# A change to a kernel

A Trainium2 kernel in Tile for eight cores. Each change is traced through the code before it is run; then its result is given, and at the end why.

## The inputs

From the reference program:

~~~python
D_MODEL = 1024
BATCH = 1
SEQ = 256
DEPTH = 2
POOL_WINDOWS = (2, 4, 8, 16)
N_POOL_GROUPS = 4
POOL_GROUP_DIM = 64
POOL_WIDTH = N_POOL_GROUPS * POOL_GROUP_DIM
DIFF_HEADS = 6
DIFF_HEAD_DIM = 64
DIFF_V_DIM = 2 * DIFF_HEAD_DIM
DIFF_QK = 2 * DIFF_HEADS * DIFF_HEAD_DIM
DIFF_WIDTH = DIFF_HEADS * DIFF_V_DIM
DIFF_QBLOCK = 128
CONV_CH = 256
CONV_WIDTH = 31
MOBA_HEADS = 6
MOBA_HEAD_DIM = 128
MOBA_WIDTH = MOBA_HEADS * MOBA_HEAD_DIM
MOBA_BLOCK = 256
MOBA_TOPK = 3
MOBA_QCHUNK = 16
MIX_WIDTH = POOL_WIDTH + DIFF_WIDTH
AB_IN = POOL_WIDTH + 2 * DIFF_QK + DIFF_WIDTH
CD_IN = 2 * CONV_CH + 3 * MOBA_WIDTH
D_FF = -(-8 * D_MODEL // (3 * 256)) * 256
N_AB = (DEPTH + 1) // 2
N_CD = DEPTH // 2
EPS = 1e-6
NEG = -1e30
kernel_name = "hybrid_pool_diffattn_conformer_moba_trunk"
_drawn_inputs = setup_float32
def setup_float32(seed: int = 0) -> dict:
    key = jax.random.key(0)
    ks = jax.random.split(key, 20)
    f32 = jnp.float32
    def nrm(k, shape, s):
        return jax.random.normal(k, shape, f32) * s
    return {
        "x": nrm(ks[0], (BATCH, SEQ, D_MODEL), 1.0),
        "norm_mix_g": 1.0 + nrm(ks[1], (DEPTH, D_MODEL), 0.02),
        "norm_ffn_g": 1.0 + nrm(ks[2], (DEPTH, D_MODEL), 0.02),
        "norm_final_g": 1.0 + nrm(ks[3], (D_MODEL,), 0.02),
        "ab_w_in": nrm(ks[4], (N_AB, D_MODEL, AB_IN), D_MODEL ** -0.5),
        "ab_w_out": nrm(ks[5], (N_AB, MIX_WIDTH, D_MODEL), MIX_WIDTH ** -0.5),
        "pool_w": nrm(ks[6], (N_AB, N_POOL_GROUPS, POOL_GROUP_DIM, POOL_GROUP_DIM), POOL_GROUP_DIM ** -0.5),
        "pool_scale": 1.0 + nrm(ks[7], (N_AB, POOL_WIDTH), 0.02),
        "diff_lambda": nrm(ks[8], (N_AB, 4, DIFF_HEAD_DIM), 0.1),
        "diff_subln_g": 1.0 + nrm(ks[9], (N_AB, DIFF_V_DIM), 0.02),
        "cd_w_in": nrm(ks[10], (N_CD, D_MODEL, CD_IN), D_MODEL ** -0.5),
        "cd_w_out": nrm(ks[11], (N_CD, MIX_WIDTH, D_MODEL), MIX_WIDTH ** -0.5),
        "conv_w": nrm(ks[12], (N_CD, CONV_WIDTH, CONV_CH), CONV_WIDTH ** -0.5),
        "conv_b": nrm(ks[13], (N_CD, CONV_CH), 0.02),
        "conv_ln_g": 1.0 + nrm(ks[14], (N_CD, CONV_CH), 0.02),
        "conv_ln_b": nrm(ks[15], (N_CD, CONV_CH), 0.02),
        "ffn_w_gate": nrm(ks[16], (DEPTH, D_MODEL, D_FF), D_MODEL ** -0.5),
        "ffn_w_up": nrm(ks[17], (DEPTH, D_MODEL, D_FF), D_MODEL ** -0.5),
        "ffn_w_down": nrm(ks[18], (DEPTH, D_FF, D_MODEL), D_FF ** -0.5),
    }
def setup_float32(seed=0):
    import zlib
    import numpy as np
    out = dict(_drawn_inputs(seed))
    spreads = {}
    factors = {'norm_ffn_g': 3.253,
     'norm_final_g': 3.013,
     'pool_scale': 7.182,
     'diff_subln_g': 3.933,
     'conv_b': 5.781,
     'conv_ln_g': 8.0,
     'conv_ln_b': 8.0}
    for name, (base, spread) in spreads.items():
        noise = np.random.default_rng([zlib.crc32(name.encode()), seed]).standard_normal(out[name].shape)
        drawn = base * np.exp(spread * noise) if base else spread * noise
        out[name] = __import__('jax').numpy.asarray(drawn.astype(out[name].dtype))
    for name, factor in factors.items():
        out[name] = (out[name] * factor).astype(out[name].dtype)
    return out
def setup_inputs():
    return {k: jnp.asarray(v).astype(jnp.bfloat16) for k, v in setup_float32(0).items()}
~~~

## The kernel

This version passes the check below.

~~~python
import heapq
import numpy as np
import ml_dtypes
import concourse.bass as bass
from concourse import mybir
AF = mybir.ActivationFunctionType
ALU = mybir.AluOpType
AX = mybir.AxisListType
BF = mybir.dt.bfloat16
F32 = mybir.dt.float32
ALL = ("core_a", "core_b", "hbm")
EPS = 1e-6
WINDOWS = (2, 4, 8, 16)
def input_shard_spec():
    return {
        "ab_w_out": (None, None, ALL),
        "cd_w_out": (None, None, ALL),
        "ffn_w_gate": (None, None, ALL),
        "ffn_w_up": (None, None, ALL),
        "ffn_w_down": (None, ALL, None),
    }
def _bf(a):
    return np.ascontiguousarray(a.astype(ml_dtypes.bfloat16))
def _consts():
    i = np.arange(128)
    ident = np.eye(128, dtype=np.float32)
    mask = np.where(i[None, :] <= i[:, None], 0.0, -1e30).astype(np.float32)
    c1 = _bf(np.concatenate([ident, mask], axis=1))
    bands = []
    s, t = i[:, None], i[None, :]
    for w in WINDOWS:
        inside = ((t - s) >= 0) & ((t - s) < w)
        first = np.where(inside, 1.0 / np.minimum(t + 1, w), 0.0) - ident
        own = np.where(inside, 1.0 / w, 0.0) - ident
        prev = np.where((t + 128 - s) < w, 1.0 / w, 0.0)
        bands += [first, own, prev]
    cband = _bf(np.concatenate(bands, axis=1))
    wide = np.zeros((128, 15 * 128), np.float32)
    wide[:, 7 * 128:8 * 128] = ident
    sel = np.zeros((128, 8, 128), np.float32)
    for p in range(128):
        for c in range(8):
            sel[p, c, (p % 16) * 8 + c] = 1.0
    same = (i[:, None] // 8 == i[None, :] // 8).astype(np.float32)
    spread = (np.arange(8)[:, None] == (i[None, :] % 8)).astype(np.float32)
    return dict(c1=c1, cband=cband, wide=_bf(wide), sel=_bf(sel.reshape(128, 1024)),
                same=np.ascontiguousarray(same), spread=_bf(spread))
HOP, LAND, LATER = 0.13, 2.4, 0.15
LAM = 8.4
START = (3.5, 4.3)
WIN0, WIN0P = (6.5, 7.5), (9.0, 9.8)
DIAG = 10.5
AT = {"y0": (20.0, 22.8), "h0": (0, 0), "r0": (0, 0), "n0": (0, 0),
      "y1": (0, 0), "h1": (0, 0), "r1": (0, 0)}
def kernel(tc, ins, outs):
    nc = tc.nc
    groups = [list(range(8))]
    pid = nc.partition_id()
    cst = {k: nc.inline_tensor(v, name="cst_" + k) for k, v in _consts().items()}
    x = ins["x"][0]
    out = outs[0][0]
    from contextlib import ExitStack
    with ExitStack() as es:
        pool = es.enter_context(tc.sbuf_pool(name="sbuf", bufs=1))
        pa = es.enter_context(tc.psum_pool(name="pacc", bufs=2))
        p1 = es.enter_context(tc.psum_pool(name="pone", bufs=1))
        names = ["y0", "h0", "r0", "n0", "y1", "h1", "o"]
        land = {(n, X): pool.tile([128, 8, 128], BF, name=f"l_{n}_{X}") for n in names for X in (0, 1)}
        for X in (0, 1):
            land["r1", X] = pool.tile([128, 1024], BF, name=f"l_r1_{X}")
            for n in ("h0", "n0", "h1"):
                land[n + "s", X] = pool.tile([128, 8, 1], F32, name=f"l_{n}s_{X}")
        land["first", 0] = pool.tile([128, 8, 1], F32, name="l_first")
        xt = [pool.tile([128, 1024], BF, name=f"x{X}") for X in (0, 1)]
        c1 = pool.tile([128, 256], BF, name="c1")
        vr = pool.tile([8, 128], BF, name="vr")
        nc.sync.dma_start(out=xt[0][:], in_=x[0:128, :])
        nc.scalar.dma_start(out=vr[:], in_=ins["norm_mix_g"][0].rearrange("(k p) -> k p", p=128))
        nc.scalar.dma_start(out=c1[:], in_=cst["c1"][:, :])
        nc.sync.dma_start(out=xt[1][:], in_=x[128:256, :])
        keys = list(land)
        with tc.collective(replica_groups=groups, shared_outs=[land[k][:] for k in keys], sems=len(keys)) as cc:
            sem = dict(zip(keys, cc.sems))
            order = {mybir.EngineType.PE, mybir.EngineType.Activation, mybir.EngineType.DVE, mybir.EngineType.Pool,
                     mybir.EngineType.SP}
            def prog(role):
                with tc.manual_schedule(engines=order):
                    _role(nc, cc, sem, land, pool, pa, p1, ins, cst, xt, c1, vr, x, out, pid, role)
            with tc.If(pid >= 2) as a0:
                prog(2)
            with a0.Else():
                with tc.If(pid == 0) as a1:
                    prog(0)
                with a1.Else():
                    prog(1)
class _Clock:
    def __init__(self):
        self.now, self.last, self.free, self.sent = 0.0, None, {}, {}
        self.pe = self.fill = None
        self.share = 0.0
    def op(self, eng, dur):
        ready = self.now if eng == self.last else self.now + HOP
        gap = ready - self.free.get(eng, 0.0)
        if eng is self.pe and gap > 0.6 and self.fill:
            for _ in range(min(int(gap * self.share / 0.25), 8)):
                self.fill()
        self.now = max(ready, self.free.get(eng, 0.0)) + dur
        self.free[eng] = self.now
        self.last = eng
    def run(self, streams):
        heap = [(t, i, g) for i, (t, g) in enumerate(streams)]
        heapq.heapify(heap)
        while heap:
            t, i, g = heapq.heappop(heap)
            self.now, self.last = t - LATER * (i == 1), None
            try:
                d = next(g)
            except StopIteration:
                continue
            t = self.now
            if d is not None:
                t = max(t, self.sent.get(d, 0.0) + LAND, AT.get(d[0], (0, 0))[d[1]]) if len(d) == 2 else max(t, d[0])
            heapq.heappush(heap, (t + LATER * (i == 1), i, g))
class _Timed:
    def __init__(self, clock, eng, base, per):
        self.clock, self.eng, self.base, self.per = clock, eng, base, per
    def __getattr__(self, name):
        call = getattr(self.eng, name)
        def timed(out, *args, **kw):
            n = 1
            for d in out.shape[1:]:
                n *= d
            dur = self.base + self.per * n
            if kw.get("op") == ALU.pow:
                dur = 0.5
            if kw.get("accum_out") is not None:
                dur += 0.09
            self.clock.op(self.eng, dur)
            return call(out, *args, **kw)
        return timed
def _role(nc, cc, sem, land, pool, pa, p1, ins, cst, xt, c1, vr, x, out, pid, role):
    attn = role == 2
    ck = _Clock()
    PE = _Timed(ck, nc.tensor, 0.005, 0.00048)
    mm, T = PE.matmul, PE.transpose
    ck.pe = nc.tensor
    ck.share = 0.5 if attn else 0.0
    ck.free[nc.tensor] = 1.6 if attn else 8.7
    act = _Timed(ck, nc.scalar, 0.06, 0.00085).activation
    V = _Timed(ck, nc.vector, 0.065, 0.00115)
    G = _Timed(ck, nc.gpsimd, 0.05, 0.0024)
    nc.scalar.preload_act_table_set("exp_and_others")
    def sb(shape, dtype, name):
        return pool.tile(shape, dtype, name=name)
    def acc(X):
        return pa.tile([128, 512], F32, name=f"acc{X}")
    def tr(X):
        return pa.tile([128, 1024], BF, name=f"acc{X}")
    def st(X):
        return p1.tile([128, 512], F32, name=f"st{X}")
    idle = p1.tile([128, 512], F32, name="idle")
    ident, mask = c1[:, 0:128], c1[:, 128:256]
    def own(src):
        return src[:, bass.ds(pid * 128, 128)] if attn else src[:, role * 128:(role + 1) * 128]
    def ld(dst, src):
        nc.sync.dma_start(out=dst, in_=src)
    def rows(src, k0, k1):
        return src[k0 * 128:k1 * 128, :].rearrange("(k p) f -> p k f", p=128)
    w0, w1 = ins["ab_w_in"][0], ins["cd_w_in"][0]
    NW0 = 384 if attn else 128
    NW1 = 384 if attn else 512
    win = [sb([128, 8, NW0], BF, "win0"), sb([128, 8, NW1], BF, "win1")]
    def load_win(l, k0, k1, js=(0, 1, 2)):
        w = (w0, w1)[l]
        if not attn:
            ld(win[l][:, k0:k1, :], rows(w[:, role * 128:(role + 1) * 128] if l == 0 else w[:, 0:512], k0, k1))
            return
        base = (256, 512)[l]
        for j in js:
            ld(win[l][:, k0:k1, j * 128:(j + 1) * 128], rows(w[:, bass.ds(pid * 128 + (base + j * 768 - 256), 128)], k0, k1))
    wo = [sb([128, 8, 128], BF, f"wo{l}") for l in (0, 1)]
    wg = [sb([128, 8, 352], BF, f"wg{l}") for l in (0, 1)]
    wu = [sb([128, 8, 352], BF, f"wu{l}") for l in (0, 1)]
    wd = [sb([128, 3, 1024], BF, f"wd{l}") for l in (0, 1)]
    def load_wo(l):
        for k in (0, 4):
            ld(wo[l][:, k:k + 4, :], rows(ins[("ab_w_out", "cd_w_out")[l]][0], k, k + 4))
    def load_gu(t, name, l, k0, k1, step):
        for k in range(k0, k1, step):
            ld(t[l][:, k:k + step, :], rows(ins[name][l], k, k + step))
    def load_wd(l):
        d = ins["ffn_w_down"][l]
        ld(wd[l][:, 0, :], d[0:128, :])
        ld(wd[l][:, 1, :], d[128:256, :])
        ld(wd[l][0:96, 2, :], d[256:352, :])
    NV = 4 if attn else 74
    if attn:
        load_win(0, 0, 4, (0, 1))
        load_win(0, 4, 8, (0, 1))
        load_win(0, 0, 8, (2,))
    else:
        load_win(0, 0, 4)
        load_win(0, 4, 8)
    vr2 = sb([NV, 128], BF, "vr2")
    if attn:
        lam_r = sb([128, 256], BF, "lam_r")
        ld(lam_r[:], ins["diff_lambda"][0].flatten().partition_broadcast(128))
    else:
        bands = sb([128, 2, 3, 128], BF, "bands")
        ld(bands[:], cst["cband"][:, role * 768:(role + 1) * 768].rearrange("p (g k t) -> p g k t", g=2, k=3))
        pw = sb([128, 128], BF, "pw")
        G.memset(pw[:], 0.0)
        for g in (0, 1):
            ld(pw[g * 64:(g + 1) * 64, g * 64:(g + 1) * 64], ins["pool_w"][0, 2 * role + g])
        for r0, n in ((4, "pool_scale"), (6, "conv_b"), (8, "conv_ln_g"), (10, "conv_ln_b")):
            ld(vr2[r0:r0 + 2, :], ins[n][:, :].rearrange("a (k p) -> (a k) p", p=128))
        ld(vr2[12:74, :], ins["conv_w"][0].rearrange("a (k p) -> (a k) p", p=128))
    ld(vr2[0:1, :], own(ins["norm_ffn_g"][0:1, :]))
    ld(vr2[1:2, :], own(ins["norm_mix_g"][1:2, :]))
    ld(vr2[2:3, :], own(ins["norm_ffn_g"][1:2, :]))
    ld(vr2[3:4, :], ins["diff_subln_g"][:, :])
    xc = sb([128, 2, 128], BF, "xc")
    ld(xc[:], (x[:, bass.ds(pid * 128, 128)] if attn else x[:, role * 128:(role + 1) * 128]).rearrange("(k p) f -> p k f", p=128))
    load_wo(0)
    load_gu(wg, "ffn_w_gate", 0, 0, 8, 4)
    load_gu(wu, "ffn_w_up", 0, 0, 8, 4)
    load_wd(0)
    er = sb([128, 1024], BF, "er")
    sel = sb([128, 8, 128], BF, "sel")
    same = sb([128, 128], F32, "same")
    spread = sb([8, 128], BF, "spread")
    g8 = sb([8, 128], BF, "g8")
    ld(spread[:], cst["spread"][:, :])
    ld(g8[:], ins["norm_final_g"][:].rearrange("(c f) -> c f", f=128))
    gates = []
    def gate(t):
        g = sb([1, 8], t.dtype, f"gate{len(gates)}")
        gates.append(g)
        ld(g[:], t[0:1, 0:8])
    def load_parts():
        for k in range(0, 8, 4):
            for j in range(3) if attn else (0,):
                load_win(1, k, k + 4, (j,))
                yield
        for t, n in ((wo, "cd_w_out"), (wg, "ffn_w_gate"), (wu, "ffn_w_up")):
            for k in range(0, 8, 4):
                ld(t[1][:, k:k + 4, :], rows(ins[n][1 if n[0] == "f" else 0], k, k + 4))
                yield
        d = ins["ffn_w_down"][1]
        for k in (0, 1):
            ld(wd[1][:, k, :], d[k * 128:(k + 1) * 128, :])
            yield
        ld(wd[1][0:96, 2, :], d[256:352, :])
        yield
        wide = cst["wide"]
        ld(er[:], wide[:, bass.ds(896 - pid * 128, 1024)] if attn else wide[:, 896 - role * 128:1920 - role * 128])
        yield
        ld(same[:], cst["same"][:, :])
        ld(sel[:], cst["sel"][:, :].rearrange("p (c m) -> p c m", c=8))
        yield
    parts = load_parts()
    def loads(t, n):
        gate(t)
        for _ in range(n):
            next(parts, None)
    ones = sb([128, 128], BF, "ones")
    V.memset(ones[:], 1.0)
    mhalf = sb([128, 1], F32, "mhalf")
    V.memset(mhalf[:], -0.5)
    identf = sb([128, 128], F32, "identf")
    vec = sb([128, 8], F32, "vec")
    vec2 = sb([128, NV], F32, "vec2")
    gf = sb([128, 128], F32, "gf")
    h = [sb([128, 128], F32, f"h{X}") for X in (0, 1)]
    if attn:
        qz = [sb([128, 2, 128], BF, f"qz{X}") for X in (0, 1)]
        for X in (0, 1):
            V.memset(qz[X][:], 0.0)
        gsub = sb([128, 1], F32, "gsub")
        nlam = sb([128, 1], F32, "nlam")
    else:
        diag = sb([128, 62, 128], BF, "diag")
        wh = sb([128, 62], BF, "wh")
        centre = sb([128, 2, 128], BF, "centre")
        onesf = sb([128, 128], F32, "onesf")
        lnh = sb([128, 4], F32, "lnh")
        V.memset(onesf[:], 1.0)
        V.memset(centre[:, 1, :], -1.0 / 256)
    def send(key, src, **pat):
        ck.sent[key] = ck.now
        inc = cc.remote_dma_broadcast_einops(land[key][:], src, remote_sem=sem[key], **pat)
        cc.wait_inc(sem[key], inc, acquire=[land[key][:]])
    def gather(n, X, src):
        send((n, X), src, repeat="R p f -> S p R f")
    frow = sb([128, 512], BF, "frow")
    G.memset(frow[:], 1.0)
    def fill():
        nc.tensor.matmul(idle[:], ones[:], frow[:], start=True, stop=True)
    ck.fill = fill
    gather("first", 0, mhalf[:, 0:1])
    def powh(m, tag):
        yield
        r = sb([128, 1], F32, tag)
        G.tensor_tensor(r[:], m, mhalf[:], op=ALU.pow)
        yield
        return r
    def setup():
        vp = tr(0)
        T(vp[:, 0:8], vr[:], ident[0:8, 0:8])
        V.tensor_copy(vec[:], vp[:, 0:8])
        V.tensor_copy(identf[:], ident)
        if attn:
            yield (LAM,)
            lp = sb([128, 2, 64], F32, "lp")
            lr = lam_r[:].rearrange("p (a b c) -> p a b c", a=2, b=2)
            V.tensor_tensor(lp[:], lr[:, :, 0, :], lr[:, :, 1, :], op=ALU.mult)
            ls = sb([128, 2], F32, "ls")
            V.tensor_reduce(ls[:], lp[:], axis=AX.X, op=ALU.add)
            le = sb([128, 2], F32, "le")
            act(le[:], ls[:], AF.Exp)
            V.scalar_tensor_tensor(nlam[:], le[:, 1:2], -0.2, le[:, 0:1], op0=ALU.add, op1=ALU.subtract)
    def setup2(X):
        vp = tr(X)
        T(vp[:, 0:NV], vr2[:], ident[0:NV, 0:NV])
        V.tensor_copy(vec2[:], vp[:, 0:NV])
        yield
        for i in (0, 1):
            xcp = tr(X)
            T(xcp[:, 0:128], xc[:, i, :], ident)
            act(h[i][:], xcp[:, 0:128], AF.Copy)
        if attn:
            V.tensor_scalar(gsub[:], vec2[:, 3:4], 0.8, None, op0=ALU.mult)
            return
        V.tensor_scalar(wh[:], vec2[:, 12:74], 0.5, None, op0=ALU.mult)
        V.tensor_scalar(centre[:, 0, :], ident, -1.0 / 256, None, op0=ALU.add)
        V.tensor_scalar(lnh[:], vec2[:, 8:12], 0.5, None, op0=ALU.mult)
    ready = []
    def diags():
        while not ready:
            yield (ck.now + 0.5,)
        def some(eng, j, n):
            eng.tensor_tensor(diag[:, j:j + n, :], ident.unsqueeze(1).to_broadcast([128, n, 128]),
                              wh[:, j:j + n].unsqueeze(2).to_broadcast([128, n, 128]), op=ALU.mult)
        for i in range(13):
            t = ck.now
            some(G, 36 + 2 * i, 2)
            if i < 12:
                ck.now = t
                some(V, 3 * i, 3)
            yield
    def gains():
        gp = acc(1)
        mm(gp[:, 0:128], spread[:], g8[:], start=True, stop=True)
        act(gf[:], gp[:, 0:128], AF.Copy)
        yield
    kT, vS, qTs = [None, None], [None, None], [None, None]
    xT, uS = [None, None], [None, None]
    hb = {}
    first = ((64, 0), (0, 64))
    def publish(n, X, p, col, last=False):
        hg = sb([128, 128], BF, f"hg_{n}{X}")
        V.tensor_scalar(hg[:], p, vec2[:, col:col + 1], None, op0=ALU.mult)
        gather(n, X, hg[:])
        yield
        sq = sb([128, 128], BF, f"sq_{n}{X}")
        act(sq[:], p, AF.Square)
        yield
        ss = acc(X)
        mm(ss[:, 0:1], sq[:], ones[:, 0:1], start=True, stop=True)
        yield
        s1 = sb([128, 1], F32, f"ss_{n}{X}")
        V.tensor_copy(s1[:], ss[:, 0:1])
        gather(n + "s", X, s1[:])
        yield
        if last:
            hb[X] = sb([128, 128], BF, f"hb{X}")
            act(hb[X][:], p, AF.Copy)
        else:
            V.tensor_copy(h[X][:], p)
    def half_rstd(n, X):
        yield n + "s", X
        j = sb([128, 8], F32, f"rj_{n}{X}")
        m = sb([128, 1], F32, f"rm_{n}{X}")
        V.tensor_scalar(j[:], land[n + "s", X][:].rearrange("p r b -> p (r b)"), 4.0 / 1024, 4.0 * EPS,
                        op0=ALU.mult, op1=ALU.add, accum_out=m[:])
        return (yield from powh(m[:], f"rr_{n}{X}"))
    def l0_pre(X):
        sq = sb([128, 1024], BF, f"xsq{X}")
        ss = sb([128, 1], F32, f"xss{X}")
        if X == 0:
            act(sq[:], xt[X][:], AF.Square, accum_out=ss[:])
        ta, tb = tr(X), tr(X)
        for k in range(8):
            t, i = (ta, k) if k < 5 else (tb, k - 5)
            T(t[:, i * 128:(i + 1) * 128], xt[X][:, k * 128:(k + 1) * 128], ident)
        o = xT[X] = sb([128, 8, 128], BF, f"xT{X}")
        V.tensor_tensor(o[:, 0:5, :], ta[:, 0:640].rearrange("p (k t) -> p k t", k=5),
                        vec[:, 0:5].unsqueeze(2).to_broadcast([128, 5, 128]), op=ALU.mult)
        for k in range(5, 8):
            act(o[:, k, :], tb[:, (k - 5) * 128:(k - 4) * 128], AF.Copy, scale=vec[:, k:k + 1])
        if X == 1:
            act(sq[:], xt[X][:], AF.Square, accum_out=ss[:])
        m = sb([128, 1], F32, f"xm{X}")
        V.tensor_scalar(m[:], ss[:], 1.0 / 1024, EPS, op0=ALU.mult, op1=ALU.add)
        return (yield from powh(m[:], f"xr{X}"))
    def qkv(X, src, l, rstd, qscale, kscale):
        w = win[l]
        p, pv = acc(X), acc(X)
        for k in range(8):
            mm(p[:, 0:256], src[:, k, :], w[:, k, 0:256], start=(k == 0), stop=(k == 7))
            if k % 4 == 3:
                yield
        for k in range(8):
            mm(pv[:, 0:128], src[:, k, :], w[:, k, 256:384], start=(k == 0), stop=(k == 7))
        yield
        r = rstd if l == 0 else (yield from rstd)
        qk = sb([128, 256], BF, f"qk{l}{X}")
        V.tensor_scalar(qk[:], p[:, 0:256], r[:], kscale, op0=ALU.mult, op1=ALU.mult)
        yield
        v = vS[X] = sb([128, 128], BF, f"v{l}{X}")
        if kscale == 1.0:
            act(v[:], pv[:, 0:128], AF.Copy, scale=r[:])
        else:
            V.tensor_scalar(v[:], pv[:, 0:128], r[:], kscale, op0=ALU.mult, op1=ALU.mult)
        tk = tr(X)
        T(tk[:, 0:128], qk[:, 128:256], ident)
        tq = tr(X)
        T(tq[:, 0:128], qk[:, 0:128], ident)
        yield
        kT[X] = sb([128, 128], BF, f"kT{l}{X}")
        V.tensor_copy(kT[X][:], tk[:, 0:128])
        ck.now -= 0.2
        if l == 1:
            qT = sb([128, 128], BF, f"qT{l}{X}")
            act(qT[:], tq[:, 0:128], AF.Copy, scale=qscale)
            qTs[X] = [qT[:]]
        else:
            for u in (0, 1):
                rs = slice(u * 64, (u + 1) * 64)
                act(qz[X][rs, u, :], tq[rs, 0:128], AF.Copy, scale=qscale)
            qTs[X] = [qz[X][:, u, :] for u in (0, 1)]
        yield
    def probs(X, subs, res):
        nk = 128 * (X + 1)
        ss = [acc(X) for _ in range(subs)]
        for u in range(subs):
            for kt in range(X + 1):
                o = ss[u][:, kt * 128:(kt + 1) * 128]
                if kt == X:
                    mm(o, ident, mask, start=True, stop=False)
                mm(o, qTs[X][u], kT[kt][:], start=(kt != X), stop=True)
        yield
        nm = sb([128, subs], F32, f"nm{subs}{X}")
        for u in reversed(range(subs)):
            V.tensor_reduce(nm[:, u:u + 1], ss[u][:, 0:nk], axis=AX.X, op=ALU.max, negate=True)
            yield
        for u in reversed(range(subs)):
            P = sb([128, nk], BF, f"P{subs}{u}{X}")
            sm = sb([128, 1], F32, f"sm{subs}{u}{X}")
            act(P[:], ss[u][:, 0:nk], AF.Exp, bias=nm[:, u:u + 1], accum_out=sm[:])
            res[:0] = [(P, sm)]
            yield
    def transposed(a, X, tag):
        n = X + 1
        t = tr(X)
        for j in range(n):
            T(t[:, j * 128:(j + 1) * 128], a[:, j * 128:(j + 1) * 128], ident)
        yield
        o = sb([128, n, 128], BF, tag)
        V.tensor_copy(o[:].rearrange("p a b -> p (a b)"), t[:, 0:n * 128])
        yield
        return o
    def l0_attn(X):
        t0 = ck.now
        r = yield from l0_pre(X)
        ck.now = t0
        yield (WIN0[X],)
        yield from qkv(X, xT[X], 0, r, 0.125, 1.0)
        if X == 1:
            yield from setup2(X)
        res = []
        yield from probs(X, 2, res)
        (P0, s0), (P1, s1) = res
        nk = 128 * (X + 1)
        ri = sb([128, 1], F32, f"ri{X}")
        V.reciprocal(ri[:], s1[:])
        c = sb([128, 1], F32, f"cc{X}")
        V.scalar_tensor_tensor(c[:], ri[:], nlam[:], s0[:], op0=ALU.mult, op1=ALU.mult)
        a = sb([128, nk], BF, f"a{X}")
        V.scalar_tensor_tensor(a[:], P1[:], c[:], P0[:], op0=ALU.mult, op1=ALU.add)
        e0 = sb([128, 1], F32, f"e0{X}")
        V.scalar_tensor_tensor(e0[:], s0[:], EPS, s0[:], op0=ALU.mult, op1=ALU.mult)
        yield
        aT = yield from transposed(a, X, f"aT0{X}")
        o = st(X)
        for kt in range(X + 1):
            mm(o[:, 0:128], aT[:, kt, :], vS[kt][:], start=(kt == 0), stop=(kt == X))
        yield
        sq = sb([128, 128], BF, f"osq{X}")
        ss = sb([128, 1], F32, f"oss{X}")
        act(sq[:], o[:, 0:128], AF.Square, accum_out=ss[:])
        yield
        m = sb([128, 1], F32, f"om{X}")
        V.tensor_scalar(m[:], ss[:], 1.0 / 128, e0[:], op0=ALU.mult, op1=ALU.add)
        rr = yield from powh(m[:], f"orr{X}")
        yield
        y = sb([128, 128], BF, f"y{X}")
        V.tensor_scalar(y[:], o[:, 0:128], rr[:], None, op0=ALU.mult)
        yield
        t = tr(X)
        T(t[:, 0:128], y[:], ident)
        yield
        yT = sb([128, 128], BF, f"yT0{X}")
        V.tensor_scalar(yT[:], t[:, 0:128], gsub[:], None, op0=ALU.mult)
        gather("y0", X, yT[:])
        yield
        loads(yT, (3, 2)[X])
    def l0_pool(X):
        t0 = ck.now
        r = yield from l0_pre(X)
        ck.now = t0
        if X == 0:
            yield from setup2(X)
            ready.append(True)
        yield (WIN0P[X],)
        p = acc(X)
        for k in range(8):
            mm(p[:, 0:128], xT[X][:, k, :], win[0][:, k, :], start=(k == 0), stop=(k == 7))
        yield
        u = uS[X] = sb([128, 128], BF, f"u{X}")
        V.tensor_scalar(u[:], p[:, 0:128], r[:], None, op0=ALU.mult)
        yield
        dT = st(X)
        for g in (0, 1):
            cols = slice(g * 64, (g + 1) * 64)
            if X == 0:
                mm(dT[cols, 0:128], uS[0][:, cols], bands[:, g, 0, :], start=True, stop=True)
            else:
                mm(dT[cols, 0:128], uS[0][:, cols], bands[:, g, 2, :], start=True, stop=False)
                mm(dT[cols, 0:128], uS[1][:, cols], bands[:, g, 1, :], start=False, stop=True)
        yield
        d = sb([128, 128], BF, f"dT{X}")
        V.tensor_copy(d[:], dT[:, 0:128])
        yield
        yp = acc(X)
        mm(yp[:, 0:128], pw[:], d[:], start=True, stop=True)
        yield
        yT = sb([128, 128], BF, f"yT0{X}")
        V.tensor_scalar(yT[:], yp[:, 0:128], vec2[:, 4 + role:5 + role], None, op0=ALU.mult)
        gather("y0", X, yT[:])
        ck.share = 0.6
    def out_proj(X, l):
        p = st(X)
        mm(p[:, 0:128], identf[:], h[X][:], start=True, stop=False)
        yield f"y{l}", X
        Y = land[f"y{l}", X]
        for k in range(8):
            if l == 1 and X == 0 and k < 2:
                for i in (0, 1):
                    o = first[i][0]
                    mm(p[:, o:o + 64], wo[l][:, k, :], Y[:, i, k * 64:(k + 1) * 64], start=False, stop=False)
                continue
            if l == 1 and k < 2:
                rhs = Y[:, 0:2, k * 64:(k + 1) * 64]
                o = p[:, 0:128].rearrange("p (a b) -> p a b", a=2)
            else:
                rhs, o = Y[:, k, :], p[:, 0:128]
            mm(o, wo[l][:, k, :], rhs, start=False, stop=(k == 7))
        yield
        yield from publish(f"h{l}", X, p[:, 0:128], 0 if l == 0 else 2, last=(l == 1))
    def ffn(X, l):
        yield f"h{l}", X
        n = f"h{l}"
        H = land[n, X]
        g, u = acc(X), acc(X)
        for k in range(8):
            mm(g[:, 0:352], H[:, k, :], wg[l][:, k, :], start=(k == 0), stop=(k == 7))
            if k % 4 == 3:
                yield
        for k in range(4):
            mm(u[:, 0:352], H[:, k, :], wu[l][:, k, :], start=(k == 0), stop=False)
        yield
        for k in range(4, 8):
            mm(u[:, 0:352], H[:, k, :], wu[l][:, k, :], start=False, stop=(k == 7))
        yield
        ck.now -= 1.4
        rh = yield from half_rstd(n, X)
        r2 = sb([128, 1], F32, f"r2{l}{X}")
        V.scalar_tensor_tensor(r2[:], rh[:], 2.0, rh[:], op0=ALU.mult, op1=ALU.mult)
        yield
        th = sb([128, 352], BF, f"th{l}{X}")
        act(th[:], g[:, 0:352], AF.Tanh, scale=rh[:])
        yield
        w = sb([128, 352], BF, f"fw{l}{X}")
        V.scalar_tensor_tensor(w[:], th[:], 1.0, g[:, 0:352], op0=ALU.add, op1=ALU.mult)
        yield
        a = sb([128, 352], BF, f"fa{l}{X}")
        V.scalar_tensor_tensor(a[:], w[:], r2[:], u[:, 0:352], op0=ALU.mult, op1=ALU.mult)
        yield
        t, t2 = tr(X), tr(X)
        for j in (0, 1):
            T(t[:, j * 128:(j + 1) * 128], a[:, j * 128:(j + 1) * 128], ident)
        T(t2[0:96, 0:128], a[:, 256:352], ident)
        yield
        aT = sb([128, 3, 128], BF, f"faT{l}{X}")
        V.tensor_copy(aT[:, 0:2, :].rearrange("p a b -> p (a b)"), t[:, 0:256])
        ck.now -= 0.3
        act(aT[0:96, 2, :], t2[0:96, 0:128], AF.Copy)
        yield
        kk = [128, 128, 96]
        part = sb([128, 8, 128], BF, f"part{l}{X}")
        pf = part[:].rearrange("p a b -> p (a b)")
        ps = [acc(X), acc(X)]
        for half in (0, 1):
            p = ps[half]
            c = slice(half * 512, half * 512 + 512)
            if l == 0:
                for dt in range(4):
                    cd = (half * 4 + dt) * 128
                    for j in range(3):
                        mm(p[:, dt * 128:(dt + 1) * 128], wd[l][0:kk[j], j, cd:cd + 128], aT[0:kk[j], j, :],
                           start=(j == 0), stop=(j == 2))
            else:
                mm(p[:], hb[X][:], er[:, c], start=True, stop=False)
                for j in range(3):
                    mm(p[:], aT[0:kk[j], j, :], wd[l][0:kk[j], j, c], start=False, stop=(j == 2))
            yield
            if half == 0:
                t1 = ck.now
                act(pf[:, 0:512], ps[0][:], AF.Copy)
                yield
                ck.now = t1
        act(pf[:, 512:1024], ps[1][:], AF.Copy)
        if l == 0:
            send(("r0", X), part[:], rearrange="R p S f -> S p R f")
        else:
            send(("r1", X), pf, rearrange="R (S t) f -> S (R t) f")
    def reduce0(X):
        p = st(X)
        mm(p[:, 0:128], identf[:], h[X][:], start=True, stop=False)
        yield "r0", X
        R = land["r0", X]
        for k in range(8):
            mm(p[:, 0:128], ident, R[:, k, :], start=False, stop=(k == 7))
        yield
        yield from publish("n0", X, p[:, 0:128], 1)
    def l1_attn(X):
        yield "n0", X
        yield from qkv(X, land["n0", X], 1, half_rstd("n0", X), 128 ** -0.5, 2.0)
        res = []
        yield from probs(X, 1, res)
        ((P, sm),) = res
        ri = sb([128, 1], F32, f"ri1{X}")
        V.reciprocal(ri[:], sm[:])
        a = sb([128, 128 * (X + 1)], BF, f"a1{X}")
        V.tensor_scalar(a[:], P[:], ri[:], None, op0=ALU.mult)
        yield
        aT = yield from transposed(a, X, f"aT1{X}")
        o = st(X)
        for kt in range(X + 1):
            mm(o[:, 0:128], vS[kt][:], aT[:, kt, :], start=(kt == 0), stop=(kt == X))
        yield
        yT = sb([128, 128], BF, f"yT1{X}")
        V.tensor_copy(yT[:], o[:, 0:128])
        gather("y1", X, yT[:])
    cv = []
    def l1_conv(X):
        yield "n0", X
        t0 = X * 128 + first[role][X]
        lo = t0 if (role, X) == (0, 1) else max(t0 - 30, 0)
        n = t0 + 64 - lo
        H = land["n0", X]
        ls = slice(lo - X * 128, lo - X * 128 + n)
        pr = [acc(X), acc(X)]
        w = win[1]
        for c in (2, 3, 0, 1):
            for k in range(8):
                mm(pr[c // 2][:, (c % 2) * n:(c % 2 + 1) * n], w[:, k, c * 128:(c + 1) * 128], H[:, k, ls],
                   start=(k == 0), stop=(k == 7))
        yield
        ck.now -= 1.0
        r = yield from half_rstd("n0", X)
        dr = sb([128, n], F32, f"cdr{X}")
        V.tensor_scalar(dr[:], ident[:, ls], r[:], 2.0, op0=ALU.mult, op1=ALU.mult)
        yield
        rp = st(X)
        mm(rp[:, 0:n], onesf[:], dr[:], start=True, stop=True)
        yield
        Rt = sb([128, n], F32, f"cR{X}")
        act(Rt[:], rp[:, 0:n], AF.Copy)
        yield
        Rb = Rt[:].unsqueeze(1).to_broadcast([128, 2, n])
        uv, bv = [p[:, 0:2 * n].rearrange("p (c t) -> p c t", c=2) for p in pr]
        br = sb([128, 2, n], F32, f"cbr{X}")
        V.tensor_tensor(br[:], bv, Rb, op=ALU.mult)
        yield
        e = sb([128, 2, n], F32, f"ce{X}")
        act(e[:], br[:], AF.Tanh, scale=0.5)
        yield
        ck.now -= 0.3
        ur = sb([128, 2, n], F32, f"cur{X}")
        V.tensor_tensor(ur[:], uv, Rb, op=ALU.mult)
        yield
        if role == 0:
            if X == 0:
                cv.append(sb([128, 2, 158], BF, "chg"))
            hg, at, base = cv[0], lo - 34, t0 - 30 - 34
        else:
            hg, at, base = sb([128, 2, 94], BF, f"chg{X}"), 94 - n, 0
            if X == 0:
                V.memset(hg[:, :, 0:30], 0.0)
        V.scalar_tensor_tensor(hg[:, :, at:at + n], e[:], 1.0, ur[:], op0=ALU.add, op1=ALU.mult)
        yield
        cp = [acc(X), acc(X)]
        for c in (0, 1):
            for j in range(31):
                mm(cp[c][:, 0:64], diag[:, 2 * j + c, :], hg[:, c, base + j:base + j + 64], start=(j == 0), stop=(j == 30))
        yield
        cb = sb([128, 2, 64], BF, f"cb{X}")
        act(cb[:, 0, :], cp[0][:, 0:64], AF.Identity, bias=vec2[:, 6:7])
        yield
        V.tensor_scalar(cb[:, 1, :], cp[1][:, 0:64], vec2[:, 7:8], None, op0=ALU.add)
        yield
        dp = acc(X)
        for c in (0, 1):
            for c2 in (c, 1 - c):
                mm(dp[:, c * 64:(c + 1) * 64], centre[:, 0 if c2 == c else 1, :], cb[:, c2, :], start=(c2 == c), stop=(c2 != c))
        yield
        dq = sb([128, 2, 64], BF, f"cdq{X}")
        act(dq[:].rearrange("p a b -> p (a b)"), dp[:, 0:128], AF.Square)
        yield
        va = st(X)
        for c in (0, 1):
            mm(va[0:64, 0:1], dq[:, c, :], ones[:, 0:1], start=(c == 0), stop=(c == 1))
        yield
        vm = sb([64, 1], F32, f"cvm{X}")
        V.tensor_scalar(vm[:], va[0:64, 0:1], 1.0 / 256, EPS, op0=ALU.mult, op1=ALU.add)
        yield
        rs = sb([64, 1], F32, f"crs{X}")
        G.tensor_tensor(rs[:], vm[:], mhalf[0:64, :], op=ALU.pow)
        yield
        ds = sb([64, 64], F32, f"cds{X}")
        V.tensor_scalar(ds[:], identf[0:64, 0:64], rs[:], None, op0=ALU.mult)
        yield
        rb = st(X)
        mm(rb[:, 0:64], onesf[0:64, :], ds[:], start=True, stop=True)
        yield
        rbs = sb([128, 64], F32, f"crbs{X}")
        act(rbs[:], rb[:, 0:64], AF.Copy)
        yield
        z = sb([128, 2, 64], F32, f"cz{X}")
        V.tensor_tensor(z[:], dp[:, 0:128].rearrange("p (c t) -> p c t", c=2), rbs[:].unsqueeze(1).to_broadcast([128, 2, 64]), op=ALU.mult)
        yield
        tz = sb([128, 2, 64], F32, f"ctz{X}")
        zh = sb([128, 2, 64], F32, f"czh{X}")
        for c in (0, 1):
            V.tensor_scalar(zh[:, c, :], z[:, c, :], lnh[:, c:c + 1], lnh[:, 2 + c:3 + c], op0=ALU.mult, op1=ALU.add)
            yield
            act(tz[:, c, :], zh[:, c, :], AF.Tanh)
            if c == 0:
                ck.now -= 0.2
            yield
        yT = sb([128, 128], BF, f"yT1{X}")
        fl = lambda t: t[:].rearrange("p a b -> p (a b)")
        V.scalar_tensor_tensor(yT[:], fl(tz), 1.0, fl(zh), op0=ALU.add, op1=ALU.mult)
        gather("y1", X, yT[:])
    def final(X):
        yield "r1", X
        R = land["r1", X]
        p = st(X)
        for c in range(8):
            mm(p[:, 0:128], sel[:, c, :], R[:, c * 128:(c + 1) * 128], start=(c == 0), stop=(c == 7))
        yield
        sq = sb([128, 128], F32, f"zsq{X}")
        ss = sb([128, 1], F32, f"zss{X}")
        act(sq[:], p[:, 0:128], AF.Square, accum_out=ss[:])
        yield
        tot = acc(X)
        mm(tot[:, 0:1], same[:], ss[:], start=True, stop=True)
        yield
        m = sb([128, 1], F32, f"zm{X}")
        V.tensor_scalar(m[:], tot[:, 0:1], 1.0 / 1024, EPS, op0=ALU.mult, op1=ALU.add)
        r = yield from powh(m[:], f"zr{X}")
        yield
        o = sb([128, 128], BF, f"o{X}")
        V.scalar_tensor_tensor(o[:], p[:, 0:128], r[:], gf[:], op0=ALU.mult, op1=ALU.mult)
        gather("o", X, o[:])
        if role == 0:
            ld(out[X * 128:(X + 1) * 128, :].flatten().rearrange("(R p f) -> p R f", R=8, p=128), land["o", X][:])
    def stream(X):
        yield from (l0_attn if attn else l0_pool)(X)
        yield from out_proj(X, 0)
        if X == 1:
            loads(h[1], 5 if attn else 4)
            yield from gains()
        yield from ffn(X, 0)
        yield from reduce0(X)
        if X == 1:
            loads(h[1], 8)
        yield from (l1_attn if attn else l1_conv)(X)
        yield from out_proj(X, 1)
        if X == 1:
            loads(hb[1], 9)
        yield from ffn(X, 1)
        yield from final(X)
    streams = [(START[0], stream(0)), (START[1], stream(1)), (0.0, setup())]
    if not attn:
        streams.append((DIAG, diags()))
    ck.run(streams)
    import sys as _s; print("SENT", role, {f"{a}{b}": round(t+9,1) for (a,b),t in ck.sent.items()}, file=_s.stderr, flush=True)
~~~

## The check

Each version is built for the chip and then run in the instruction-level simulator with its race detector on. The run must end, and the outputs must be finite and agree with the reference within bounds. A version can fail by a data race, a semaphore race, a deadlock, NaN or inf, wrong values, a read of memory that it has not written, or a refusal by the build. The simulator fills memory that was never written with NaN and refuses most reads of bytes that still belong to an earlier tile. Tile gives a tile its slot at its first write; tiles of one tag take their slots in the order in which the code first writes them, while other ready work may be reordered; a deadlock over slots is found when the kernel is built. The race detector takes semaphore waits and drains, with what follows from them, as order. Queue order serves between TensorE's matmuls and transposes, except in the row-tile case below; on another engine it does not order a compute instruction's write after an earlier compute instruction's read, whatever the distance. It also counts as data races, when nothing orders them, two engines on one PSUM bank and 32-partition quadrant, reads included; two matmuls from different row tiles of one tiling mode into one bank and quadrant; and two Pool instructions in which different Q7 cores both read or both write the same 16 partitions, the cores being counted from each operand's start partition. A wait on an engine's compute instruction covers its earlier compute instructions. Most reads of SBUF or PSUM bytes last written under another tensor's name are refused, padding included.

## Change 1, to the kernel above

~~~diff
--- before.py
+++ after.py
@@ -35,23 +35,20 @@
         prev = np.where((t + 128 - s) < w, 1.0 / w, 0.0)
         bands += [first, own, prev]
     cband = _bf(np.concatenate(bands, axis=1))
-    wide = np.zeros((128, 15 * 128), np.float32)
-    wide[:, 7 * 128:8 * 128] = ident
-    sel = np.zeros((128, 8, 128), np.float32)
-    for p in range(128):
-        for c in range(8):
-            sel[p, c, (p % 16) * 8 + c] = 1.0
-    same = (i[:, None] // 8 == i[None, :] // 8).astype(np.float32)
-    spread = (np.arange(8)[:, None] == (i[None, :] % 8)).astype(np.float32)
-    return dict(c1=c1, cband=cband, wide=_bf(wide), sel=_bf(sel.reshape(128, 1024)),
+    p, m = np.arange(128)[:, None], np.arange(64)[None, :]
+    tok = (p % 16) == (m // 4)
+    sel = [tok & (m % 4 == c) for c in range(4)] + [tok & (p // 16 == 2 * (m % 4) + e) for e in (0, 1)]
+    j = np.arange(64)
+    same = (j[:, None] // 4 == j[None, :] // 4).astype(np.float32)
+    spread = (np.arange(4)[:, None] == (j[None, :] % 4)).astype(np.float32)
+    return dict(c1=c1, cband=cband, sel=_bf(np.concatenate(sel, axis=1).astype(np.float32)),
                 same=np.ascontiguousarray(same), spread=_bf(spread))
-HOP, LAND, LATER = 0.13, 2.4, 0.15
+HOP, LAND, LATER = 0.13, 2.0, 0.6
 LAM = 8.4
 START = (3.5, 4.3)
 WIN0, WIN0P = (6.5, 7.5), (9.0, 9.8)
 DIAG = 10.5
-AT = {"y0": (20.0, 22.8), "h0": (0, 0), "r0": (0, 0), "n0": (0, 0),
-      "y1": (0, 0), "h1": (0, 0), "r1": (0, 0)}
+AT = {"y0": (19.0, 22.5), "y1": (51.0, 56.5)}
 def kernel(tc, ins, outs):
     nc = tc.nc
     groups = [list(range(8))]
@@ -64,9 +61,11 @@
         pool = es.enter_context(tc.sbuf_pool(name="sbuf", bufs=1))
         pa = es.enter_context(tc.psum_pool(name="pacc", bufs=2))
         p1 = es.enter_context(tc.psum_pool(name="pone", bufs=1))
-        names = ["y0", "h0", "r0", "n0", "y1", "h1", "o"]
+        names = ["y0", "h0", "r0", "n0", "y1", "h1"]
         land = {(n, X): pool.tile([128, 8, 128], BF, name=f"l_{n}_{X}") for n in names for X in (0, 1)}
         for X in (0, 1):
+            land["o", X] = pool.tile([64, 8, 256], BF, name=f"l_o_{X}")
+            land["e", X] = pool.tile([128, 128], BF, name=f"l_e_{X}")
             land["r1", X] = pool.tile([128, 1024], BF, name=f"l_r1_{X}")
             for n in ("h0", "n0", "h1"):
                 land[n + "s", X] = pool.tile([128, 8, 1], F32, name=f"l_{n}s_{X}")
@@ -144,7 +143,6 @@
     PE = _Timed(ck, nc.tensor, 0.005, 0.00048)
     mm, T = PE.matmul, PE.transpose
     ck.pe = nc.tensor
-    ck.share = 0.5 if attn else 0.0
     ck.free[nc.tensor] = 1.6 if attn else 8.7
     act = _Timed(ck, nc.scalar, 0.06, 0.00085).activation
     V = _Timed(ck, nc.vector, 0.065, 0.00115)
@@ -225,13 +223,12 @@
     load_gu(wg, "ffn_w_gate", 0, 0, 8, 4)
     load_gu(wu, "ffn_w_up", 0, 0, 8, 4)
     load_wd(0)
-    er = sb([128, 1024], BF, "er")
-    sel = sb([128, 8, 128], BF, "sel")
-    same = sb([128, 128], F32, "same")
-    spread = sb([8, 128], BF, "spread")
-    g8 = sb([8, 128], BF, "g8")
+    sel = sb([128, 6, 64], BF, "sel")
+    same = sb([64, 64], F32, "same")
+    spread = sb([4, 64], BF, "spread")
+    g4 = sb([4, 256], BF, "g4")
     ld(spread[:], cst["spread"][:, :])
-    ld(g8[:], ins["norm_final_g"][:].rearrange("(c f) -> c f", f=128))
+    ld(g4[:], ins["norm_final_g"][:].rearrange("(c f) -> c f", f=256))
     gates = []
     def gate(t):
         g = sb([1, 8], t.dtype, f"gate{len(gates)}")
@@ -252,11 +249,8 @@
             yield
         ld(wd[1][0:96, 2, :], d[256:352, :])
         yield
-        wide = cst["wide"]
-        ld(er[:], wide[:, bass.ds(896 - pid * 128, 1024)] if attn else wide[:, 896 - role * 128:1920 - role * 128])
-        yield
         ld(same[:], cst["same"][:, :])
-        ld(sel[:], cst["sel"][:, :].rearrange("p (c m) -> p c m", c=8))
+        ld(sel[:], cst["sel"][:, :].rearrange("p (c m) -> p c m", c=6))
         yield
     parts = load_parts()
     def loads(t, n):
@@ -264,13 +258,15 @@
         for _ in range(n):
             next(parts, None)
     ones = sb([128, 128], BF, "ones")
+    frow = sb([128, 512], BF, "frow")
     V.memset(ones[:], 1.0)
+    V.memset(frow[:], 1.0)
     mhalf = sb([128, 1], F32, "mhalf")
     V.memset(mhalf[:], -0.5)
     identf = sb([128, 128], F32, "identf")
     vec = sb([128, 8], F32, "vec")
     vec2 = sb([128, NV], F32, "vec2")
-    gf = sb([128, 128], F32, "gf")
+    gf = sb([64, 256], F32, "gf")
     h = [sb([128, 128], F32, f"h{X}") for X in (0, 1)]
     if attn:
         qz = [sb([128, 2, 128], BF, f"qz{X}") for X in (0, 1)]
@@ -292,8 +288,6 @@
         cc.wait_inc(sem[key], inc, acquire=[land[key][:]])
     def gather(n, X, src):
         send((n, X), src, repeat="R p f -> S p R f")
-    frow = sb([128, 512], BF, "frow")
-    G.memset(frow[:], 1.0)
     def fill():
         nc.tensor.matmul(idle[:], ones[:], frow[:], start=True, stop=True)
     ck.fill = fill
@@ -305,6 +299,9 @@
         yield
         return r
     def setup():
+        if attn:
+            for _ in range(5):
+                fill()
         vp = tr(0)
         T(vp[:, 0:8], vr[:], ident[0:8, 0:8])
         V.tensor_copy(vec[:], vp[:, 0:8])
@@ -350,12 +347,11 @@
             yield
     def gains():
         gp = acc(1)
-        mm(gp[:, 0:128], spread[:], g8[:], start=True, stop=True)
-        act(gf[:], gp[:, 0:128], AF.Copy)
+        mm(gp[0:64, 0:256], spread[:], g4[:], start=True, stop=True)
+        act(gf[:], gp[0:64, 0:256], AF.Copy)
         yield
     kT, vS, qTs = [None, None], [None, None], [None, None]
     xT, uS = [None, None], [None, None]
-    hb = {}
     first = ((64, 0), (0, 64))
     def publish(n, X, p, col, last=False):
         hg = sb([128, 128], BF, f"hg_{n}{X}")
@@ -373,8 +369,15 @@
         gather(n + "s", X, s1[:])
         yield
         if last:
-            hb[X] = sb([128, 128], BF, f"hb{X}")
-            act(hb[X][:], p, AF.Copy)
+            hb = sb([128, 128], BF, f"hb{X}")
+            act(hb[:], p, AF.Copy)
+            yield
+            t = tr(X)
+            T(t[:, 0:128], hb[:], ident)
+            yield
+            hT = h[X] = sb([128, 128], BF, f"hT{X}")
+            act(hT[:], t[:, 0:128], AF.Copy)
+            send(("e", X), hT[:], rearrange="R (S t) f -> S (R t) f")
         else:
             V.tensor_copy(h[X][:], p)
     def half_rstd(n, X):
@@ -475,9 +478,11 @@
         r = yield from l0_pre(X)
         ck.now = t0
         yield (WIN0[X],)
+        if X == 0:
+            fill()
+            fill()
+            ck.share = 0.5
         yield from qkv(X, xT[X], 0, r, 0.125, 1.0)
-        if X == 1:
-            yield from setup2(X)
         res = []
         yield from probs(X, 2, res)
         (P0, s0), (P1, s1) = res
@@ -502,6 +507,10 @@
         yield
         m = sb([128, 1], F32, f"om{X}")
         V.tensor_scalar(m[:], ss[:], 1.0 / 128, e0[:], op0=ALU.mult, op1=ALU.add)
+        if X == 0:
+            t1 = ck.now
+            yield from setup2(X)
+            ck.now = t1
         rr = yield from powh(m[:], f"orr{X}")
         yield
         y = sb([128, 128], BF, f"y{X}")
@@ -577,25 +586,31 @@
             mm(g[:, 0:352], H[:, k, :], wg[l][:, k, :], start=(k == 0), stop=(k == 7))
             if k % 4 == 3:
                 yield
-        for k in range(4):
-            mm(u[:, 0:352], H[:, k, :], wu[l][:, k, :], start=(k == 0), stop=False)
-        yield
-        for k in range(4, 8):
-            mm(u[:, 0:352], H[:, k, :], wu[l][:, k, :], start=False, stop=(k == 7))
-        yield
-        ck.now -= 1.4
+        t1, ck.now = ck.now, 0.0
         rh = yield from half_rstd(n, X)
         r2 = sb([128, 1], F32, f"r2{l}{X}")
         V.scalar_tensor_tensor(r2[:], rh[:], 2.0, rh[:], op0=ALU.mult, op1=ALU.mult)
+        t2, ck.now = ck.now, t1
+        for k in range(8):
+            mm(u[:, 0:352], H[:, k, :], wu[l][:, k, :], start=(k == 0), stop=(k == 7))
+            if k % 4 == 3:
+                yield
+        t3, ck.now = ck.now, max(t1, t2)
         yield
         th = sb([128, 352], BF, f"th{l}{X}")
         act(th[:], g[:, 0:352], AF.Tanh, scale=rh[:])
         yield
+        t4, ck.now = ck.now, max(ck.now, t3)
+        us = sb([128, 352], BF, f"us{l}{X}")
+        act(us[:], u[:, 0:352], AF.Copy, scale=r2[:])
+        t5, ck.now = ck.now, t4
+        yield
         w = sb([128, 352], BF, f"fw{l}{X}")
         V.scalar_tensor_tensor(w[:], th[:], 1.0, g[:, 0:352], op0=ALU.add, op1=ALU.mult)
+        ck.now = max(ck.now, t5)
         yield
         a = sb([128, 352], BF, f"fa{l}{X}")
-        V.scalar_tensor_tensor(a[:], w[:], r2[:], u[:, 0:352], op0=ALU.mult, op1=ALU.mult)
+        V.tensor_tensor(a[:], w[:], us[:], op=ALU.mult)
         yield
         t, t2 = tr(X), tr(X)
         for j in (0, 1):
@@ -621,9 +636,8 @@
                         mm(p[:, dt * 128:(dt + 1) * 128], wd[l][0:kk[j], j, cd:cd + 128], aT[0:kk[j], j, :],
                            start=(j == 0), stop=(j == 2))
             else:
-                mm(p[:], hb[X][:], er[:, c], start=True, stop=False)
                 for j in range(3):
-                    mm(p[:], aT[0:kk[j], j, :], wd[l][0:kk[j], j, c], start=False, stop=(j == 2))
+                    mm(p[:], aT[0:kk[j], j, :], wd[l][0:kk[j], j, c], start=(j == 0), stop=(j == 2))
             yield
             if half == 0:
                 t1 = ck.now
@@ -768,25 +782,29 @@
         yield "r1", X
         R = land["r1", X]
         p = st(X)
-        for c in range(8):
-            mm(p[:, 0:128], sel[:, c, :], R[:, c * 128:(c + 1) * 128], start=(c == 0), stop=(c == 7))
-        yield
-        sq = sb([128, 128], F32, f"zsq{X}")
-        ss = sb([128, 1], F32, f"zss{X}")
-        act(sq[:], p[:, 0:128], AF.Square, accum_out=ss[:])
+        for c in range(4):
+            mm(p[0:64, 0:256], sel[:, c, :], R[:, c * 256:(c + 1) * 256], start=(c == 0), stop=False)
+        for e in (0, 1):
+            mm(p[0:64, e * 128:(e + 1) * 128], sel[:, 4 + e, :], land["e", X][:], start=False, stop=(e == 1))
+        yield
+        sq = sb([64, 256], F32, f"zsq{X}")
+        ss = sb([64, 1], F32, f"zss{X}")
+        act(sq[:], p[0:64, 0:256], AF.Square, accum_out=ss[:])
         yield
         tot = acc(X)
-        mm(tot[:, 0:1], same[:], ss[:], start=True, stop=True)
-        yield
-        m = sb([128, 1], F32, f"zm{X}")
-        V.tensor_scalar(m[:], tot[:, 0:1], 1.0 / 1024, EPS, op0=ALU.mult, op1=ALU.add)
-        r = yield from powh(m[:], f"zr{X}")
-        yield
-        o = sb([128, 128], BF, f"o{X}")
-        V.scalar_tensor_tensor(o[:], p[:, 0:128], r[:], gf[:], op0=ALU.mult, op1=ALU.mult)
+        mm(tot[0:64, 0:1], same[:], ss[:], start=True, stop=True)
+        yield
+        m = sb([64, 1], F32, f"zm{X}")
+        V.tensor_scalar(m[:], tot[0:64, 0:1], 1.0 / 1024, EPS, op0=ALU.mult, op1=ALU.add)
+        yield
+        r = sb([64, 1], F32, f"zr{X}")
+        G.tensor_tensor(r[:], m[:], mhalf[0:64, :], op=ALU.pow)
+        yield
+        o = sb([64, 256], BF, f"o{X}")
+        V.scalar_tensor_tensor(o[:], p[0:64, 0:256], r[:], gf[:], op0=ALU.mult, op1=ALU.mult)
         gather("o", X, o[:])
         if role == 0:
-            ld(out[X * 128:(X + 1) * 128, :].flatten().rearrange("(R p f) -> p R f", R=8, p=128), land["o", X][:])
+            ld(out[X * 128:(X + 1) * 128, :].flatten().rearrange("(R p f) -> p R f", R=8, p=64), land["o", X][:])
     def stream(X):
         yield from (l0_attn if attn else l0_pool)(X)
         yield from out_proj(X, 0)
@@ -800,7 +818,7 @@
         yield from (l1_attn if attn else l1_conv)(X)
         yield from out_proj(X, 1)
         if X == 1:
-            loads(hb[1], 9)
+            loads(h[1], 9)
         yield from ffn(X, 1)
         yield from final(X)
     streams = [(START[0], stream(0)), (START[1], stream(1)), (0.0, setup())]
~~~

### Trace

1. The diff in order.
 - `_consts`: `wide` goes, `sel` becomes 128x384, `same` 64x64, `spread` 4x64.
 - Clock constants: `LAND` 2.0, `LATER` 0.6, `AT` only for y0 and y1.
 - Landing tiles: `o` becomes [64, 8, 256]; `e` [128, 128] is new.
 - `share` is set later, and `er` goes.
 - `sel`, `same`, `spread`, `g4` and `gf` take new shapes. One load part is dropped.
 - `frow` is memset on VectorE.
 - `fill()` is called in `setup` and in `l0_attn`.
 - `publish(last)` transposes `hb` through `tr(X)` into `hT` and sends "e".
 - `setup2` moves to stream 0 of the attention role.
 - `ffn` is reordered, with a new `us`. The `er` matmul goes.
 - `final` is rewritten to 64 partitions by 256 columns.

2. Constants against the final sum. "r1" uses `R (S t) f -> S (R t) f`, so landing row p = 16R + t. `sel` block c is 1 where p%16 == m//4 and m%4 == c. For m = 0, c = 0, it takes rows 0, 16, ..., 112 (token 0 from all eight cores) against columns 0:256. For m = 37, it takes token 9 and c = 1, columns 256:512. For m = 63, it takes token 15 and c = 3, columns 768:1024. Other c blocks give zero for that m. The sum is right.

3. Does the residual land in the right columns? "e" row p = 16R + t holds core R's 128 features. `sel[:, 4+e]` needs p%16 == m//4 and p//16 == 2*(m%4)+e. For m = 37: R = 2, 3 for e = 0, 1. These are features 256:384 and 384:512, written to output columns 0:128 and 128:256, which agrees. For m = 63: R = 6, 7. The removed `er` matmul put the same bf16 `hb` into the same columns, so nothing is counted twice or lost.

4. Orientation of `hT`. In `out_proj`, `wo` is stationary, so p is [feature, token]. `hb` copies it and `T` makes [token, feature], as the pattern "R (S t) f" needs. The output of `T` is bf16 in a bf16 `tr` tile, and ScalarE evacuates it. Legal.

5. Who writes land "e" before `final` reads it? `send(("e", X))` issues the broadcast and `cc.wait_inc(sem[key], inc, acquire=[land[key][:]])`. It is traced in `publish`, long before `final` of the same stream. Although `final` yields only on "r1", that yield merely sets clock time; the real wait comes from the acquire on "e". `sem` is built from `list(land)`, now 25 keys with one send each, so no two keys share a semaphore. Closed.

6. Accumulation in `final`. c = 0 has start=True over `p[0:64, 0:256]`, clearing quadrants 0 and 1 of the `st` bank and then setting bits on columns 0:256. c = 1..3 and both e matmuls have start=False, so they add. Columns 0:128 end on e = 0 with stop=False. Does a missing stop matter? The Trainium skill's PSUM page says last_mm has no observable effect on hardware and that a synchronised read of a partial sum is allowed. The ScalarE read follows all six by dependency. Whether the builder or simulator objects to the open flag, no printed line shows; a small doubt stays.

7. The rest of `final`. `tot` is K = 64, M = 64, fp32, summing groups of four rows: 4 x 256 = 1024 features, matching 1.0/1024. `same` is 64x64 with `ss` [64, 1]. The Pool pow takes `m` [64, 1] and `mhalf[0:64, :]`, all SBUF. `o` is [64, 256]; row m is token m//4, chunk m%4, so flattened (R p f) with p = 64 and f = 256 covers 8 x 16384 = 128 x 1024 elements in order. `gf` row m is `g4` row m%4 by `spread`. Consistent.

8. Load parts. Attention: 6 + 6 + 3 + 1 = 16 parts; calls of 3, 2, 5, 8 offer 18. Pool: 2 + 6 + 3 + 1 = 12; calls of 4 and 8 take all. `sel` and `same` are therefore issued before `final` in both. `loads(h[1], 9)` then only gates on `h[1]`, which `publish` rebound to bf16 `hT`; the gate takes `t.dtype`. Nothing after it needs the old float `h[1]`.

9. Does the moved `setup2` come too late for a reader? `gsub`, `h` and `vec2` are now traced at stream 0's "om" step. Stream 0 reads `gsub` later in the same generator. Stream 1 starts its projection at 7.5 against 6.5, has more work, and is held back by 0.6, so its `gsub` read is traced later. `out_proj` waits to clock 19.0. `nlam` is traced at 8.4; stream 0's sixteen projection matmuls alone run from 6.5 to about 8.05, and the scaling, transposes, scores and exponentials precede its read. `vp` and the two `xcp` tiles rotate through tag acc0 while `o` sits in `st0`; each is read before its slot returns. Closed.

10. `ffn` slots. g takes one acc slot, u the other, and `half_rstd` between them touches no PSUM. `us` reads u on ScalarE while `w` reads g on VectorE: different banks. Both readers are traced before `t, t2` need slots, and each of those waits for an earlier tile already consumed. `ck.now = 0.0` is only clock; the yield on "h0s" lifts it to sent + 2.0. Algebra: w = (tanh + 1)g and us = u·r2, whose product is the old a apart from one bf16 rounding.

11. `publish(last)`: ss takes acc(X) and is copied out, then t takes the other slot and is read by `act`; g of `ffn` follows. No cycle. `fill` writes only `idle`, from `ones` and `frow`, whose VectorE memsets are traced earlier.

12. Could cores wait on each other crosswise? `AT` holds y0 at 19.0/22.5 and y1 at 51/56.5, so a core sends h0 of stream 0 before waiting on y0 of stream 1. The danger would be a conv core tracing its y1 of stream 1 after its wait on r1 of stream 0; r1 needs the whole `ffn` plus two exchanges after y1 of stream 0, while stream 1 trails by a few microseconds. No reversal appears, though the full clock was not run by hand.

13. Space: `o` adds 4 KiB, `us` about 3 KiB and `e` 0.5 KiB, while `er` and most of `sel` go. Growth is small.

14. Weighing. No certain fault is found. The riskiest new access is the land "e" read in `final`, closed by `acquire=[land[key][:]]`. Remaining doubts are the missing stop on columns 0:128 and the cross-core order set by new clock constants. A pass is expected.

Verdict before the run: it passes the check (chance of passing: 82 in 100).

### Result

The version passed the check.

## Why change 1 passed

A near version read memory that it had not written, or went out of bounds:

~~~text
concourse.bass_interp.WorkerFailure: Worker process crashed during simulation: 3 (exit code 1), 4 (exit code 1), 5 (exit code 1), 6 (exit code 1), 7 (exit code 1)
Worker 3 raised RuntimeError: Attempt to read data for sbuf tensor h0_200 (id: 59) accessed memory that's uninitialized
(The other workers' errors are in this exception's `raised`, and on stderr.)
~~~

From that version to this one:

~~~diff
--- before.py
+++ after.py
@@ -484,6 +484,4 @@
             ck.share = 0.5
         yield from qkv(X, xT[X], 0, r, 0.125, 1.0)
-        if X == 1:
-            yield from setup2(X)
         res = []
         yield from probs(X, 2, res)
@@ -510,4 +508,8 @@
         m = sb([128, 1], F32, f"om{X}")
         V.tensor_scalar(m[:], ss[:], 1.0 / 128, e0[:], op0=ALU.mult, op1=ALU.add)
+        if X == 0:
+            t1 = ck.now
+            yield from setup2(X)
+            ck.now = t1
         rr = yield from powh(m[:], f"orr{X}")
         yield
@@ -781,8 +783,8 @@
         R = land["r1", X]
         p = st(X)
+        for c in range(4):
+            mm(p[0:64, 0:256], sel[:, c, :], R[:, c * 256:(c + 1) * 256], start=(c == 0), stop=False)
         for e in (0, 1):
-            mm(p[0:64, e * 128:(e + 1) * 128], sel[:, 4 + e, :], land["e", X][:], start=True, stop=False)
-        for c in range(4):
-            mm(p[0:64, 0:256], sel[:, c, :], R[:, c * 256:(c + 1) * 256], start=False, stop=(c == 3))
+            mm(p[0:64, e * 128:(e + 1) * 128], sel[:, 4 + e, :], land["e", X][:], start=False, stop=(e == 1))
         yield
         sq = sb([64, 256], F32, f"zsq{X}")
~~~

The place most easily broken is the residual `h`. `out_proj` traces `mm(p[:, 0:128], identf[:], h[X][:], start=True, stop=False)` before its `yield f"y{l}", X`, so nothing in `AT` delays that read. For layer 0 the attention role's only earlier writer is `act(h[i][:], xcp[:, 0:128], AF.Copy)` in `setup2`.

In the near version stream 1 ran `setup2` after its own `qkv`, while stream 0 read `h[0]`. Only the estimated clock in `ck.run` ordered the two. A read traced ahead of its write gets no dependency on it. The message, "sbuf tensor h0_200 ... uninitialized", fits that. It names no reader or writer, but workers 3 to 7 run the attention role, and there every later read of `h[0]` follows a write by `publish` in the same generator. The layer-0 read in `out_proj` is thus the only one that could come before any write; the clock race itself was not run by hand.

The third hunk of that diff touches no `h` and is not what the message reports. In the near version both `e` matmuls had `start=True`; by the Trainium skill's PSUM page the second clears the bits of the whole bank in their quadrants, so the `c == 0` matmul would overwrite columns 0:128 and lose that half of the residual. That is a separate fault, of wrong values on a chip.

The rule, that a version can fail by a read of memory that it has not written, comes from the check and the message. Here `if X == 0:` followed by `yield from setup2(X)` puts the writes of `h`, `vec2` and `gsub` in the same generator as stream 0's `out_proj`. Generator order then guarantees write before read for stream 0. Stream 1 still relies on being traced later. In the original kernel the `X == 1` placement passed under other clock constants (`LATER` 0.15), likely because they traced the write first.

On a chip. No chip run of this version is shown, and a pass in the simulator leaves that open.

The trace in hindsight. Step 9 decided it: it asked whether the moved `setup2` comes too late and closed stream 0 by the "same generator". One reason there is false: "`out_proj` waits to clock 19.0". Its matmul on `h[X]` is traced before the `y0` yield; 19.0 delays only what follows. Step 9 never tested `h` at that read, the buffer in the near version's message. Its order for stream 1 is an estimate. The figure "about 8.05" is too low: it adds only the sixteen durations (1.55), while `ck.run` resets `last` at each resumption, so `op` adds `HOP` in each of the three segments and the projections end near 8.44 at the earliest. That only strengthens the order it was used for, `nlam` written before its read. Recounted and correct: 16 and 12 load parts, 25 semaphore keys.

The pass settles, for the simulator, step 6's doubt about the missing stop and step 12's about cross-core order, which was not run by hand.

To carry over. When initialisation moves between interleaved generators, find each buffer's first read, including matmuls traced before a yield, and check that program order in one generator, rather than an estimated clock, puts the write first.
